# A change to a kernel

A Trainium2 kernel in raw Bass. Each change is traced through the code before it is run; then its result is given, and at the end why.

## The inputs

From the reference program:

~~~python
D_MODEL = 1024
BATCH = 1
SEQ = 256
DEPTH = 2
N_MIXERS = 2
N_SSD_LAYERS = (DEPTH + 1) // 2
N_HGRN_LAYERS = DEPTH // 2
NORM_EPS = 1e-6
SSD_EXPAND = 2
SSD_D_INNER = SSD_EXPAND * D_MODEL
SSD_HEAD_DIM = 64
SSD_N_HEADS = SSD_D_INNER // SSD_HEAD_DIM
SSD_N_GROUPS = 4
SSD_HEADS_PER_GROUP = SSD_N_HEADS // SSD_N_GROUPS
SSD_D_STATE = 128
SSD_CONV_WIDTH = 4
SSD_CONV_DIM = SSD_D_INNER + 2 * SSD_N_GROUPS * SSD_D_STATE
SSD_IN_DIM = SSD_D_INNER + SSD_CONV_DIM + SSD_N_HEADS
SSD_NORM_GROUP = SSD_D_INNER // SSD_N_GROUPS
SSD_CHUNK = 128
HGRN_EXPAND = 128
HGRN_N_HEADS = D_MODEL // HGRN_EXPAND
HGRN_K_DIM = HGRN_EXPAND
HGRN_V_DIM = D_MODEL // HGRN_N_HEADS
HGRN_FORGET_DIM = HGRN_N_HEADS * HGRN_K_DIM
HGRN_IN_DIM = 2 * HGRN_FORGET_DIM + 2 * D_MODEL
HGRN_CHUNK = 64
PEER_N_KEYS = 128
PEER_N_EXPERTS = PEER_N_KEYS * PEER_N_KEYS
PEER_N_HEADS = 8
PEER_D_QUERY = 256
PEER_D_HALF = PEER_D_QUERY // 2
PEER_TOPK = 16
PEER_TOKEN_BLOCK = 128
~~~

The reference program's inputs, by name, type and shape:

~~~text
x: float32 [1, 256, 1024]
mix_norm_g: float32 [2, 1024]
ffn_norm_g: float32 [2, 1024]
final_norm_g: float32 [1024]
ssd_w_in: float32 [1, 1024, 5152]
ssd_conv_w: float32 [1, 4, 3072]
ssd_conv_b: float32 [1, 3072]
ssd_dt_bias: float32 [1, 32]
ssd_a_log: float32 [1, 32]
ssd_d_skip: float32 [1, 32]
ssd_norm_g: float32 [1, 2048]
ssd_w_out: float32 [1, 2048, 1024]
hgrn_w_in: float32 [1, 1024, 4096]
hgrn_lb_logits: float32 [2, 1024]
hgrn_norm_g: float32 [1, 128]
hgrn_w_out: float32 [1, 1024, 1024]
peer_w_query: float32 [2, 1024, 2048]
peer_sub_keys: float32 [2, 8, 2, 128, 128]
peer_u: float32 [2, 16384, 1024]
peer_v: float32 [2, 16384, 1024]
~~~

## The kernel

This version passes the check below. Parts that the changes do not touch are left out, as marked.

~~~python
from contextlib import ExitStack
import concourse.bass as bass
from concourse import mybir
F32 = mybir.dt.float32
F32R = mybir.dt.float32r
U32 = mybir.dt.uint32
ALU = mybir.AluOpType
ACT = mybir.ActivationFunctionType
AX = mybir.AxisListType
P = 128
D = 1024
KC = D // P
T = 256
NB = T // P
TILE = KC * P
EPS = 1e-6
SSD_TILES = 40
CONV = 24
XT = 16
HEADS = 32
GROUPS = 4
HGRN_HEADS = 8
HCHUNK = 64
PH = 8
KEYS = 128
TOPK = 16
RAW = 4
SPL = 4
BANKS = 4
STREAM = [("ssd_in", SSD_TILES), ("ssd_out", 16), ("q0", 16), ("u0", 128), ("v0", 128),
          ("hgrn_in", 32), ("hgrn_out", 8), ("q1", 16), ("u1", 128), ("v1", 128)]
FIRST, POOL_LO, DVE_LO = {}, {}, {}
EVAC = {}
# ... lines 34 to 42 left out
COUNT = dict(STREAM)
STAGES = [n for n, _ in STREAM]
PAR = {}
# ... lines 46 to 50 left out
NPAR = _at
LEVELS = [1, 2, 4, 8, 16, 32, 64]
CON = {"ident": 0, "iota": 1, "tri": 2, "lev": 3}
NCON = 3 + len(LEVELS)
IN_STREAM = 3
ACTS = {"ssd_in": 1, "y0": 2, "y1": 3, "q0": 4, "hgrn_in": 5, "hgrn_out": 6, "q1": 7}
SCRATCH0 = 72
def trunk(nc, x_t, par, con, w_dt, weights, sub_keys, out_t):
    ctx = ExitStack()
    def sb(name, shape, dt=F32):
        return ctx.enter_context(nc.sbuf_tensor(name, shape, dt))
    def sem(name):
        return ctx.enter_context(nc.semaphore(name))
    with ctx:
# ... lines 65 to 74 left out
        ones = sb("ones", [P, P])
# ... lines 76 to 81 left out
        var = sb("var", [P, T])
# ... lines 83 to 87 left out
        bank = [ctx.enter_context(nc.psum_tensor(f"bank{i}", [P, 512], F32)) for i in range(8)]
        flat = big[:, :, :].rearrange("p a b -> p (a b)")
        def work(at, n, m=1):
            v = flat[:, at:at + n]
            return v if m == 1 else v.rearrange("p (m n) -> p m n", m=m)
        def par_at(name, i=0, rows=P):
            a = PAR[name][0] + i
            return pars[0:rows, a:a + 1]
        def acc(m):
            return bank[4 + m // 2][:, (m % 2) * T:(m % 2 + 1) * T]
        raw_in = [sem(f"raw_in{r}") for r in range(RAW)]
        hi_done = sem("hi_done")
        lo_pool = sem("lo_pool")
        lo_dve = sem("lo_dve")
        mm_done = sem("mm_done")
        evac = sem("evac")
        x_in = sem("x_in")
        par_in = sem("par_in")
        tri_in = sem("tri_in")
        lev_in = sem("lev_in")
        keys_in = sem("keys_in")
        stored = sem("stored")
        ones_set = sem("ones_set")
        sq_done = sem("sq_done")
        ms_done = sem("ms_done")
        var_done = sem("var_done")
        sd_done = sem("sd_done")
        hn_done = sem("hn_done")
        hhi_done = sem("hhi_done")
        hlo_done = sem("hlo_done")
        x_done = sem("x_done")
        own = sem("own")
        pads = sem("pads")
        conv_step = sem("conv_step")
        conv_act = sem("conv_act")
# ... lines 123 to 185 left out
        sq = work(0, 2048, KC)
        hn = work(2048, 2048, KC)
        zs = work(0, 4096, XT)
        xc = work(4096, 6144, CONV)
        pad = work(10240, CONV * (T + 3), CONV)
# ... lines 191 to 236 left out
        def level_bank(n, b):
            return bank[4 * (n % 2 if n > IN_STREAM else 1) + b]
        lst = small
        def rounds(eng, name, body, first=True, last=False):
            n = COUNT[name] // RAW
            a, b = int(first), n - int(last)
            if first:
                body(0)
            if b > a:
                with eng.Fori(a, b) as i:
                    body(i)
            if last:
                body(n - 1)
        block = ctx.enter_context(nc.Block())
        @block.sync
        def _(sp):
            sp.dma_start(pars[:, :], par).then_inc(par_in, 16)
            sp.dma_start(x[:, :, :], x_t).then_inc(x_in, 16)
            sp.dma_start(ident[:, :], con[CON["ident"]]).then_inc(par_in, 16)
            sp.dma_start(iota[:, :], con[CON["iota"]]).then_inc(par_in, 16)
            sp.dma_start(wdt[:, :, :], w_dt).then_inc(par_in, 16)
            sp.dma_start(tri, con[CON["tri"]]).then_inc(tri_in, 16)
            def load(name, i, r, before):
                if before is not None:
                    lo, count = before
                    sp.wait_ge(lo, count)
                sp.dma_start(raw[:, r, :, :], weights[name][RAW * i + r]
                             .rearrange("p (k c) -> p k c", k=KC)).then_inc(raw_in[r], 16)
            prev = None
            for name in STAGES:
                v = name[0] == "v"
                lo, at = (lo_dve, DVE_LO) if v else (lo_pool, POOL_LO)
                if name in ("q0", "q1"):
                    sp.wait_ge(hlo_done, 2 * ACTS["y1" if name == "q0" else "hgrn_out"])
                    sp.dma_start(sk, sub_keys[int(name[1])]).then_inc(keys_in, 16)
                def body(i):
                    for r in range(RAW):
                        if isinstance(i, int) and i == 0:
                            before = None
                            if prev is not None:
                                plo, pat = (lo_dve, DVE_LO) if prev[0] == "v" else (lo_pool, POOL_LO)
                                before = plo, pat[prev] + COUNT[prev] - RAW + r + 1
                        else:
                            before = lo, at[name] + RAW * i + r - RAW + 1
                        load(name, i, r, before)
                if name == "hgrn_in":
                    body(0)
                    sp.wait_ge(x_done, 2)
                    sp.dma_start(lev, con[CON["lev"]:NCON].rearrange("n p q -> p n q")).then_inc(lev_in, 16)
                    with sp.Fori(1, COUNT[name] // RAW) as i:
                        body(i)
                else:
                    rounds(sp, name, body)
                prev = name
            for e in range(2):
                ks = slice(4 * e, 4 * e + 4)
                sp.wait_ge(hn_done, 9 + e)
                sp.dma_start(out_t[:, ks, :], hn[:, ks, :]).then_inc(stored, 16)
            sp.wait_ge(stored, 32)
        @block.gpsimd
        def _(pool):
            nc.gpsimd.memset(pad[:, :, 0:3], 0.0).then_inc(pads, 1)
            def lo(name, i, r):
                g = FIRST[name] + RAW * i + r
                pool.wait_ge(hi_done, g + 1)
                nc.gpsimd.tensor_tensor(wlo[:, r, :, :], raw[:, r, :, :], whi[:, r, :, :].bitcast(F32),
                                        ALU.subtract).then_inc(lo_pool, 1)
            def los(name, a=0):
                with pool.Fori(a, COUNT[name] // RAW) as i:
                    for r in range(RAW):
                        lo(name, i, r)
            for layer in range(2):
                if layer == 0:
                    los("ssd_in")
                    los("ssd_out")
                else:
                    for r in range(RAW):
                        lo("hgrn_in", 0, r)
                    pool.wait_ge(x_done, 2)
                    nc.gpsimd.memset(reset, 1.0).then_inc(hset, 1)
                    nc.gpsimd.memset(att, 0.0).then_inc(hset, 1)
                    pool.wait_ge(hset, 2)
                    nc.gpsimd.memset(reset.rearrange("p h (c l) -> p (h c) l", l=HCHUNK)[:, :, 0:1],
                                     0.0).then_inc(hset, 1)
                    los("hgrn_in", 1)
                    los("hgrn_out")
                los(f"q{layer}")
                los(f"u{layer}")
                pool.wait_ge(lt_v, layer + 1)
                def differences(i):
                    for q in range(4):
                        if not (isinstance(i, int) and i == 0 and layer == 0):
                            pool.wait_ge(ohb_done, 64 * layer + 4 * i + q - 3)
                        n = 4 * i + q
                        nc.gpsimd.tensor_tensor(
                            dif[q], iota[:, :].unsqueeze(1).to_broadcast([P, 5, P]),
                            fives[:, bass.ds(n, 1), :].rearrange("p a b -> p (a b)").unsqueeze(2)
                            .to_broadcast([P, 5, P]), ALU.subtract).then_inc(dif_done, 1)
                differences(0)
                with pool.Fori(1, 16) as i:
                    differences(i)
                name = f"v{layer}"
                def c_lo(i):
                    for r in range(RAW):
                        j = RAW * i + r
                        pool.wait_ge(chi, 128 * layer + j + 1)
                        nc.gpsimd.tensor_tensor(hlo[:, r, :], big[:, bass.ds(j, 1), :].rearrange("p a b -> p (a b)"),
                                                hhi[:, r, :].bitcast(F32), ALU.subtract).then_inc(clo, 1)
                with pool.Fori(0, 32) as i:
                    c_lo(i)
        @block.scalar
        def _(act):
            def hi(g, r):
                act.wait_ge(raw_in[r], 16 * (g // RAW + 1) if isinstance(g, int) else 4 * (g - r) + 16)
                if not isinstance(g, int) or g >= SPL:
                    act.wait_ge(mm_done, g - SPL + 1)
                nc.scalar.activation(whi[:, r, :, :], raw[:, r, :, :], ACT.Copy).then_inc(hi_done, 1)
            def stream(name, out, a=0, b=None, last=False):
                def body(i, end=False):
                    for r in range(RAW):
                        g = FIRST[name] + RAW * i + r
                        if not end or r < 2:
                            hi(g + 2, (r + 2) % RAW)
                        out(RAW * i + r, r, g)
                b = COUNT[name] // RAW if b is None else b
                if a == 0 and name == "ssd_in" or b - a == 1:
                    body(a)
                    a += 1
                if b - int(last) > a:
                    with act.Fori(a, b - int(last)) as i:
                        body(i)
                if last:
                    body(b - 1, end=True)
            def copy_to(dst):
                def out(t, r, g):
                    act.wait_ge(mm_done, g + 1)
                    nc.scalar.activation(dst(t), bank[r][:, 0:T], ACT.Copy).then_inc(evac, 1)
                return out
            def col(t):
                return big[:, bass.ds(t, 1), :].rearrange("p a b -> p (a b)")
            def norm(n, ready, value):
                nc.scalar.preload_act_table(ACT.Sqrt)
                act.wait_ge(ready, value)
                nc.scalar.activation(sq, x[:, :, :], ACT.Square).then_inc(sq_done, 1)
                act.wait_ge(var_done, n + 1)
                nc.scalar.activation(rstd[:, :], var[:, :], ACT.Sqrt).then_inc(sd_done, 1)
            def acts_hi(src, ready, *values):
                for e in range(2):
                    act.wait_ge(ready, values[e])
                    nc.scalar.activation(hhi[:, 4 * e:4 * e + 4, :], src[:, 4 * e:4 * e + 4, :],
                                         ACT.Copy).then_inc(hhi_done, 1)
            hi(0, 0)
            hi(1, 1)
            norm(0, x_in, 16)
            acts_hi(hn, hn_done, 1, 2)
            act.wait_ge(par_in, 64)
            act.wait_ge(dt_v, 1)
            nc.scalar.activation(small[0:HEADS, 1, :], small[0:HEADS, 1, :], ACT.Exp).then_inc(dt_a, 1)
            nc.scalar.activation(aexp[:, :], par_at("a_log", 0, HEADS), ACT.Exp).then_inc(dt_a, 1)
            act.wait_ge(lb_v, 1)
            nc.scalar.activation(lbt[:, 0:2, :], lbt[:, 0:2, :], ACT.Exp).then_inc(lb_a, 1)
            act.wait_ge(dt_v, 2)
            nc.scalar.activation(small[0:HEADS, 3, :], small[0:HEADS, 2, :], ACT.Ln).then_inc(dt_a, 1)
            act.wait_ge(dt_v, 3)
            nc.scalar.activation(small[0:HEADS, 3, 0:P], small[0:HEADS, 3, 0:P], ACT.Exp).then_inc(dt_a, 1)
            nc.scalar.preload_act_table(ACT.Silu)
            def to_pad(t):
                return pad[:, bass.ds(t, 1), 3:T + 3].rearrange("p a b -> p (a b)")
            def conv_silu(i):
                act.wait_ge(conv_step, 16 * i + 16)
                v = xc[:, bass.ds(4 * i, 4), :]
                nc.scalar.activation(v, v, ACT.Silu).then_inc(conv_act, 1)
            stream("ssd_in", copy_to(to_pad), 0, CONV // RAW)
            for q in range(CONV // 4 - 2):
                conv_silu(q)
            stream("ssd_in", copy_to(lambda t: col(t - CONV)), CONV // RAW)
            for q in range(CONV // 4 - 2, CONV // 4):
                conv_silu(q)
            act.wait_ge(evac, SSD_TILES)
            nc.scalar.activation(zs, zs, ACT.Silu).then_inc(z_act, 1)
            for q in range(HEADS // 2):
                act.wait_ge(seg_v, q + 1)
# ... lines 419 to 426 left out
            for g in range(GROUPS):
                nc.scalar.activation(state[:, g, :], bank[4 + g][:, :], ACT.Copy).then_inc(st_a, 1)
            nc.scalar.preload_act_table(ACT.Sqrt)
            def y_square(g):
                act.wait_ge(y_v, g + 1)
                nc.scalar.activation(ysquare[g], xc[:, 4 * g:4 * g + 4, :], ACT.Square).then_inc(ysq, 1)
            def y_root(e):
                act.wait_ge(yvar, e + 1)
                v = yvars[:, 2 * e:2 * e + 2, :]
                nc.scalar.activation(v, v, ACT.Sqrt).then_inc(ysd, 1)
            def out_hi(i):
                for r in range(RAW):
                    hi(FIRST["ssd_out"] + RAW * i + r + 2, (r + 2) % RAW)
            for g in range(3):
                y_square(g)
            y_root(0)
            acts_hi(xc[:, 0:KC, :], yn, 1, 2)
            y_square(3)
            out_hi(0)
            y_root(1)
            out_hi(1)
            act.wait_ge(mm_done, FIRST["ssd_out"] + KC)
            acts_hi(xc[:, KC:XT, :], yn, 3, 4)
            with act.Fori(2, 4) as i:
                out_hi(i)
            for layer in range(2):
                if layer == 1:
                    norm(2, x_done, 2)
                    acts_hi(hn, hn_done, 5, 6)
                    def level(n):
                        act.wait_ge(lev_v, n + 1)
                        nc.scalar.activation(ebuf[n % 2], ebuf[n % 2], ACT.Exp).then_inc(lev_a, 1)
                    nc.scalar.preload_act_table(ACT.Sigmoid)
                    stream("hgrn_in", copy_to(col), 0, 3)
                    act.wait_ge(evac, EVAC["hgrn_in"] + KC)
                    nc.scalar.activation(sig, fr, ACT.Sigmoid).then_inc(hg_a, 1)
                    nc.scalar.activation(kr, fr, ACT.Sigmoid, scale=-1.0).then_inc(hg_a, 1)
                    stream("hgrn_in", copy_to(col), 3, 4)
                    nc.scalar.preload_act_table_set("natural_log_exp_and_others")
                    act.wait_ge(hg_v, 1)
# ... lines 467 to 475 left out
                    for n in range(IN_STREAM, len(LEVELS) + 1):
                        level(n)
                    act.wait_ge(evac, EVAC["hgrn_out"])
                    nc.scalar.activation(gr, gr, ACT.Silu).then_inc(hg_a, 1)
                    nc.scalar.preload_act_table(ACT.Sqrt)
                    act.wait_ge(lev_mm, len(LEVELS) + 2)
# ... lines 482 to 486 left out
                    for b in range(4):
                        act.wait_ge(o_mm, b + 1)
                        nc.scalar.activation(osquare[:, 2 * b:2 * b + 2, :],
                                             bank[b][:, :].rearrange("p (h l) -> p h l", h=2),
                                             ACT.Square).then_inc(osq, 1)
                    act.wait_ge(ovar, 1)
                    nc.scalar.activation(oroot, oroot, ACT.Sqrt).then_inc(osd, 1)
                    acts_hi(on_t, on, 2, 4)
                    with act.Fori(0, 2) as i:
                        for r in range(RAW):
                            hi(FIRST["hgrn_out"] + RAW * i + r + 2, (r + 2) % RAW)
                if layer == 0:
                    norm(1, x_done, 1)
                else:
                    norm(3, evac, EVAC["q1"])
                acts_hi(hn, hn_done, 4 * layer + 3, 4 * layer + 4)
                stream(f"q{layer}", copy_to(lambda t: col(t + SCRATCH0)))
                for n in range(2 * 4):
                    act.wait_ge(sc_mm, 8 * layer + n + 1)
                    b, m = divmod(n, 4)
                    nc.scalar.activation(sc[:, b, 4 * m:4 * m + 4, :],
                                         bank[4 + n % 4][:, :].rearrange("p (m k) -> p m k", m=4),
                                         ACT.Copy).then_inc(sc_a, 1)
                nc.scalar.preload_act_table(ACT.Gelu)
                def gelu(t, r, g):
                    act.wait_ge(mm_done, g + 1)
                    nc.scalar.activation(col(t), bank[r][:, 0:T], ACT.Gelu).then_inc(evac, 1)
                stream(f"u{layer}", gelu, 0, SCRATCH0 // RAW)
                act.wait_ge(lists, 2 * layer + 2)
                stream(f"u{layer}", gelu, SCRATCH0 // RAW)
                nc.scalar.activation(lst[:, 2, :], lst[:, 2, :], ACT.Exp).then_inc(gexp, 1)
                def square(n, q):
                    act.wait_ge(dif_done, n + 1)
                    v = dif[q]
                    nc.scalar.activation(v, v.bitcast(F32), ACT.Square).then_inc(dif_sq, 1)
                def one_hots(i, last=False):
                    first = isinstance(i, int) and i == 0 and layer == 0
                    for q in range(4):
# ... lines 525 to 534 left out
                        nc.scalar.activation(oha[:, q % 2, 3, :], v[:, 4, :].bitcast(F32), ACT.Relu,
                                             bias=picks[:, 1, bass.ds(16 * i + 4 * q + 3, 1)],
                                             scale=neg_gate[:, bass.ds(4 * i + q, 1)]).then_inc(ohb_done, 1)
                square(64 * layer, 0)
                one_hots(0)
# ... lines 540 to 542 left out
                def c_hi(j, r):
                    nc.scalar.activation(hhi[:, r, :], col(j), ACT.Copy).then_inc(chi, 1)
# ... lines 545 to 548 left out
                def v_round(i, end=False):
                    for r in range(RAW):
                        g = FIRST[name] + RAW * i + r
                        last = layer == 1
                        if not (end and r >= 2 and last):
                            hi(g + 2, (r + 2) % RAW)
                        if not (end and r >= 2):
                            act.wait_ge(mm_done, g + 2 - RAW + 1)
                            c_hi(RAW * i + r + 2, (r + 2) % RAW)
                with act.Fori(0, COUNT[name] // RAW - 1) as i:
                    v_round(i)
                v_round(COUNT[name] // RAW - 1, end=True)
            norm(4, x_done, 3)
        @block.tensor
        def _(pe):
            def split(out, r, start, stop, **kw):
                n = 0
                for k in range(KC):
                    for w, h in ((whi, hhi), (whi, hlo), (wlo, hhi)):
                        ins = nc.tensor.matmul(out, w[:, r, k, :], h[:, k, :], start=start and n == 0,
                                               stop=stop and n == 3 * KC - 1, **kw)
                        n += 1
                return ins
            def tile_ready(name, i, r):
                g = FIRST[name] + RAW * i + r
                pe.wait_ge(hi_done, g + 1)
                if name[0] == "v":
                    pe.wait_ge(lo_dve, DVE_LO[name] + RAW * i + r + 1)
                else:
                    pe.wait_ge(lo_pool, POOL_LO[name] + RAW * i + r + 1)
            def project(name, a=0, b=None):
                def body(i):
                    for r in range(RAW):
                        tile_ready(name, i, r)
                        e = EVAC[name] + RAW * i + r
                        if not isinstance(e, int) or e >= BANKS:
                            pe.wait_ge(evac, e - BANKS + 1)
                        split(bank[r][:, 0:T], r, True, True).then_inc(mm_done, 1)
                b = COUNT[name] // RAW if b is None else b
                if EVAC[name] == 0 or b - a == 1:
                    body(a)
                    a += 1
                if b > a:
                    with pe.Fori(a, b) as i:
                        body(i)
            def clear():
                for b in range(4, 8):
                    nc.tensor.matmul(bank[b][:, :], zero[:, 0:P], zero[:, :], start=True, stop=True,
                                     skip_group_check=True)
            def acts(name):
                pe.wait_ge(hhi_done, 2 * ACTS[name])
                pe.wait_ge(hlo_done, 2 * ACTS[name])
            def norm(n):
                pe.wait_ge(sq_done, n + 1)
                for k in range(KC):
                    ins = nc.tensor.matmul(bank[7][:, 0:T], ones[:, :], sq[:, k, :], start=k == 0,
                                           stop=k == KC - 1)
                ins.then_inc(ms_done, 1)
            pe.wait_ge(ones_set, 2)
            norm(0)
            pe.wait_ge(hn_done, 2)
            pe.wait_ge(par_in, 64)
            for k in range(KC):
                ins = nc.tensor.matmul(bank[4][0:HEADS, 0:T], wdt[:, k, :], hn[:, k, :], start=k == 0,
                                       stop=k == KC - 1)
            ins.then_inc(dt_mm, 1)
            acts("ssd_in")
            project("ssd_in")
            pe.wait_ge(dt_v, 4)
            idn = ident[0:HEADS, 0:HEADS]
            for n, (slot, c) in enumerate([(6, 0), (6, 1), (7, 0), (7, 1), (3, 0)]):
                ins = nc.tensor.transpose(bank[4][:, T + HEADS * n:T + HEADS * (n + 1)],
                                          small[0:HEADS, slot, c * P:(c + 1) * P], idn)
            ins.then_inc(tok_mm, 1)
            pe.wait_ge(conv_act, CONV // 4)
            pe.wait_ge(evac, SSD_TILES)
            for n in range(8):
                c, q = divmod(n, 4)
# ... lines 627 to 664 left out
            def y_tiles(a, b):
                for n in range(a, b):
                    if n % 2 == 0:
                        pe.wait_ge(dec_v, 3 * (n // 2) + 3)
                    for e in range(2):
                        m = 2 * n + e
                        for hh in range(2):
                            h = 2 * m + hh
                            rows = slice(64 * hh, 64 * hh + 64)
                            for c in range(NB):
                                out = bank[n][rows, e * T + c * P:e * T + (c + 1) * P]
                                ins = nc.tensor.matmul(out, xdt[:, c, 64 * h:64 * h + 64], decay[:, c, h, :],
                                                       start=True, stop=c == 0)
                                if c == 1:
                                    hg = 64 * (h % 8)
                                    ins = nc.tensor.matmul(out, state[:, h // 8, hg:hg + 64], cexp[:, h, :],
                                                           start=False, stop=True)
                    ins.then_inc(y_mm, 1)
            def y_means(e):
                for g in range(2 * e, 2 * e + 2):
                    pe.wait_ge(ysq, g + 1)
                    for m in range(4):
                        ins = nc.tensor.matmul(bank[e][:, (g % 2) * T:(g % 2 + 1) * T], ones[:, :],
                                               ysquare[g][:, m, :], start=m == 0, stop=m == 3)
                ins.then_inc(yms, 1)
            def accumulate(i):
                for r in range(RAW):
                    m = RAW * (i % 2) + r
                    tile_ready("ssd_out", i, r)
                    split(acc(m), r, False, True, skip_group_check=True).then_inc(mm_done, 1)
            y_tiles(0, 6)
            y_means(0)
            y_tiles(6, 8)
            pe.wait_ge(y_v, 4)
            clear()
            acts("y0")
            accumulate(0)
            y_means(1)
            accumulate(1)
            acts("y1")
            accumulate(2)
            accumulate(3)
            for layer in range(2):
                if layer == 1:
                    norm(2)
                    acts("hgrn_in")
                    def level(n):
                        if n == 0:
                            pe.wait_ge(hg_v, 3)
                            kk, qq = kr, qr
                        else:
                            pe.wait_ge(lev_q, n)
                            kk = qq = ebuf[(n - 1) % 2]
                        if 1 <= n <= IN_STREAM:
                            pe.wait_ge(att_v, 4 * n)
                        elif n > IN_STREAM + 1:
                            pe.wait_ge(att_v, 4 * (n - 1))
                        for b in range(4):
                            if n == len(LEVELS) + 1 and b >= 2:
                                break
                            for m in range(4):
                                if n <= len(LEVELS):
                                    h, blk = divmod(4 * b + m, 2)
                                    ks = qs = slice(blk * P, (blk + 1) * P)
                                else:
                                    h, ks, qs = 4 * b + m, slice(0, P), slice(P, T)
                                ins = nc.tensor.matmul(level_bank(n, b)[:, P * m:P * (m + 1)],
                                                       kk[:, h, ks], qq[:, h, qs], start=True, stop=True)
                        ins.then_inc(lev_mm, 1)
                    project("hgrn_in", 0, 5)
                    for n in range(IN_STREAM):
                        level(n)
                        project("hgrn_in", 5 + n, 6 + n)
                    pe.wait_ge(evac, EVAC["hgrn_out"])
                    for n in range(4):
                        b, part = divmod(n, 2)
# ... lines 741 to 779 left out
                pe.wait_ge(keys_in, 16 * layer + 16)
                pe.wait_ge(evac, EVAC[f"u{layer}"])
                for n in range(8):
                    if n >= 4:
# ... lines 784 to 798 left out
                ins.then_inc(lt_mm, 1)
                pe.wait_ge(evac, EVAC[f"u{layer}"] + 128)
                def gates(i):
                    for q in range(4):
                        n = 64 * layer + 4 * i + q
                        pe.wait_ge(oha_done, n + 1)
                        pe.wait_ge(ohb_done, n + 1)
                        if not (isinstance(i, int) and i == 0 and layer == 0):
                            pe.wait_ge(gated, n - 3)
                        for t in range(4):
                            ins = nc.tensor.matmul(bank[q][:, P * t:P * (t + 1)], oha[:, q % 2, t, :],
                                                   ohb[q][:, t, :].bitcast(F32), start=True, stop=True)
                        ins.then_inc(gate_mm, 1)
# ... lines 812 to 817 left out
                def contract(i):
                    for r in range(RAW):
                        tile_ready(name, i, r)
                        pe.wait_ge(chi, 128 * layer + RAW * i + r + 1)
                        pe.wait_ge(clo, 128 * layer + RAW * i + r + 1)
                        for m in range(KC):
                            for w, h in ((whi, hhi), (whi, hlo), (wlo, hhi)):
                                ins = nc.tensor.matmul(acc(m), w[:, r, m, :], h[:, r, :], start=False,
                                                       stop=True, skip_group_check=True)
                        ins.then_inc(mm_done, 1)
                with pe.Fori(0, 32) as i:
                    contract(i)
            norm(4)
        @block.vector
        def _(dve):
            count = [0]
            def step(ins):
                count[0] += 1
                ins.then_inc(own, 1)
                dve.wait_ge(own, count[0])
            def norm(n, split=True):
                dve.wait_ge(ms_done, n + 1)
                nc.vector.tensor_scalar(var[:, :], bank[7][:, 0:T], EPS, None, ALU.add).then_inc(var_done, 1)
                dve.wait_ge(sd_done, n + 1)
                step(nc.vector.reciprocal(rstd[:, :], rstd[:, :]))
                for k in range(KC):
                    ins = nc.vector.scalar_tensor_tensor(out=hn[:, k, :], in0=x[:, k, :],
                                                         scalar=par_at("norm_g", n * KC + k),
                                                         in1=rstd[:, :], op0=ALU.mult, op1=ALU.mult)
                    if k % 4 == 3:
                        ins.then_inc(hn_done, 1)
            def acts_lo(src, value):
                for e in range(2):
                    ks = slice(4 * e, 4 * e + 4)
                    dve.wait_ge(hhi_done, 2 * value - 1 + e)
                    nc.vector.tensor_tensor(hlo[:, ks, :], src[:, ks, :], hhi[:, ks, :].bitcast(F32),
                                            ALU.subtract).then_inc(hlo_done, 1)
            def add_acc(value):
                dve.wait_ge(mm_done, value)
                for b in range(4):
                    v = x[:, 2 * b:2 * b + 2, :]
                    ins = nc.vector.tensor_tensor(v, v, bank[4 + b][:, :].rearrange("p (m t) -> p m t", m=2),
                                                  ALU.add)
                ins.then_inc(x_done, 1)
            nc.vector.memset(ones[:, :], 1.0 / D).then_inc(ones_set, 1)
            nc.vector.memset(zero[:, :], 0.0).then_inc(ones_set, 1)
            step(nc.vector.memset(mean[:, :], 0.0))
            at = HGRN_HEADS - 1
            nc.vector.memset(mean[:, at:at + 1], 1.0 / P).then_inc(ones_set, 1)
            dve.wait_ge(par_in, 64)
            a = PAR["lb"][0]
            lg = pars[:, a:a + 2 * KC].rearrange("p (l k) -> p l k", l=2)
            step(nc.vector.tensor_tensor(lbt[:, 2, :], lg[:, 0, :], lg[:, 1, :], ALU.max))
            nc.vector.tensor_tensor(lbt[:, 0:2, :], lg, lbt[:, 2:3, :].to_broadcast([P, 2, KC]),
                                    ALU.subtract).then_inc(lb_v, 1)
            norm(0)
            dve.wait_ge(dt_mm, 1)
            sm = lambda i: small[0:HEADS, i, :]
            v, u, w, t3, d, z, dt, acs = (sm(i) for i in range(8))
            step(nc.vector.tensor_scalar(v, bank[4][0:HEADS, 0:T], par_at("dt_bias", 0, HEADS), None, ALU.add))
            step(nc.vector.tensor_scalar(u, v, -1.0, None, ALU.mult))
            nc.vector.tensor_tensor(u, u, v, ALU.min).then_inc(dt_v, 1)
            acts_lo(hn, ACTS["ssd_in"])
            dve.wait_ge(dt_a, 2)
            nc.vector.tensor_scalar(w, u, 1.0, None, ALU.add).then_inc(dt_v, 1)
            dve.wait_ge(dt_v, 2)
            step(nc.vector.tensor_scalar(d, w, -1.0, None, ALU.add))
            step(nc.vector.tensor_scalar(z, d, 0.0, None, ALU.is_equal))
            step(nc.vector.tensor_tensor(d, d, z, ALU.add))
            step(nc.vector.reciprocal(d, d))
            step(nc.vector.tensor_tensor(z, z, u, ALU.mult))
            dve.wait_ge(dt_a, 3)
            step(nc.vector.tensor_tensor(t3, t3, u, ALU.mult))
            step(nc.vector.tensor_tensor(t3, t3, d, ALU.mult))
            step(nc.vector.tensor_tensor(t3, t3, z, ALU.add))
            step(nc.vector.scalar_tensor_tensor(out=dt, in0=v, scalar=0.0, in1=t3, op0=ALU.max, op1=ALU.add))
            step(nc.vector.tensor_scalar(d, dt, aexp[:, :], -1.0, ALU.mult, ALU.mult))
            step(nc.vector.memset(z, 1.0))
            step(nc.vector.memset(z.rearrange("p (c l) -> p c l", l=P)[:, :, 0:1], 0.0))
            step(nc.vector.tensor_tensor_scan(acs, z, d, 0.0, ALU.mult, ALU.add))
            nc.vector.tensor_scalar(t3[:, 0:P], acs[:, 0:P], -1.0, acs[:, P - 1:P], ALU.mult,
                                    ALU.add).then_inc(dt_v, 1)
            dve.wait_ge(dt_a, 4)
            nc.vector.tensor_tensor(t3[:, 0:P], t3[:, 0:P], dt[:, 0:P], ALU.mult).then_inc(dt_v, 1)
# ... lines 902 to 910 left out
            for i in range(CONV // 4):
                dve.wait_ge(evac, 4 * i + 4)
                for tap in range(4):
                    if tap:
                        dve.wait_ge(conv_step, 16 * i + 4 * tap)
                    for m in range(4 * i, 4 * i + 4):
                        src = pad[:, m, 3 - tap:3 - tap + T]
# ... lines 918 to 921 left out
                        else:
                            ins = nc.vector.scalar_tensor_tensor(out=xc[:, m, :], in0=src, scalar=cw,
                                                                 in1=xc[:, m, :], op0=ALU.mult, op1=ALU.add)
                        ins.then_inc(conv_step, 1)
            dve.wait_ge(tok_mm, 1)
            nc.vector.tensor_copy(tok5, bank[4][:, T:T + 5 * HEADS].rearrange("p (n h) -> p n h", n=5)) \
# ... lines 928 to 983 left out
            def y_vars(e):
                dve.wait_ge(yms, e + 1)
                nc.vector.tensor_scalar(yvars[:, 2 * e:2 * e + 2, :], bank[e][:, :].rearrange("p (g t) -> p g t", g=2),
                                        float(D) / 512, EPS, ALU.mult, ALU.add).then_inc(yvar, 1)
            def y_norm(e):
                dve.wait_ge(ysd, e + 1)
                v = yvars[:, 2 * e:2 * e + 2, :]
                step(nc.vector.reciprocal(v, v))
                for m in range(KC * e, KC * e + KC):
                    ins = nc.vector.scalar_tensor_tensor(out=xc[:, m, :], in0=xc[:, m, :],
                                                         scalar=par_at("ssd_g", m), in1=yvars[:, m // 4, :],
                                                         op0=ALU.mult, op1=ALU.mult)
                    if m % 4 == 3:
                        ins.then_inc(yn, 1)
# ... lines 998 to 1006 left out
            for layer in range(2):
                if layer == 1:
# ... lines 1009 to 1021 left out
                    nc.vector.tensor_tensor_scan(bc.rearrange("p h l -> p (h l)"),
                                                 reset.rearrange("p h l -> p (h l)"),
                                                 fr.rearrange("p h l -> p (h l)"), 0.0,
                                                 ALU.mult, ALU.add).then_inc(hg_v, 1)
                    dve.wait_ge(hg_v, 3)
                    dve.wait_ge(lev_in, 16)
                    def halves(v, m):
                        w = v.rearrange("p h l -> p (h l)").rearrange("p (n l) -> p n l", l=2 * m)
                        return w[:, :, 0:m], w[:, :, m:2 * m]
# ... lines 1031 to 1057 left out
                    def factors(n):
                        dve.wait_ge(lev_a, n + 1)
                        m = LEVELS[n] if n < len(LEVELS) else P
                        (el, eu), (kl, _), (_, qu) = (halves(v, m) for v in (ebuf[n % 2], kr, qr))
                        nc.vector.tensor_tensor(eu, eu, qu, ALU.mult)
                        nc.vector.tensor_tensor(el, el, kl, ALU.mult).then_inc(lev_q, 1)
                    def merge(n):
                        mask = ident[:, :] if n == 0 else lev[:, n - 1, :]
                        dve.wait_ge(lev_mm, n + 1)
                        if n:
                            dve.wait_ge(att_v, 4 * n)
                        for b in range(4):
                            nc.vector.copy_predicated(
                                att[:, 4 * b:4 * b + 4, :],
                                mask.bitcast(U32).unsqueeze(1).to_broadcast([P, 4, P]),
                                level_bank(n, b)[:, :].rearrange("p (m l) -> p m l", m=4)) \
                                .then_inc(att_v, 1)
# ... lines 1075 to 1088 left out
                    dve.wait_ge(oms, 1)
                    nc.vector.tensor_scalar(oroot, bank[4][0:HGRN_HEADS, 0:T], EPS, None, ALU.add).then_inc(ovar, 1)
                    dve.wait_ge(osd, 1)
                    nc.vector.reciprocal(oroot, oroot).then_inc(orec, 1)
# ... lines 1093 to 1098 left out
                    for m in range(KC):
                        dve.wait_ge(mm_done, FIRST["hgrn_out"] + m + 1)
                        nc.vector.tensor_tensor(x[:, m, :], x[:, m, :], bank[m % BANKS][:, 0:T],
                                                ALU.add).then_inc(evac, 1)
                    dve.wait_ge(evac, EVAC["q1"])
                norm(1 + 2 * layer)
                acts_lo(hn, ACTS[f"q{layer}"])
                tc = [0]
                def own_step(ins, before=[0]):
                    tc[0] += 1
                    ins.then_inc(tk, 1)
                def settle():
                    dve.wait_ge(tk, tk_base + tc[0])
                tk_base = layer * TK_STEPS
                def top16(values, indices, src, spare):
                    n = range(len(src))
                    for i in n:
# ... lines 1116 to 1181 left out
                def multiply(grp, b):
                    dve.wait_ge(gate_mm, 64 * layer + grp + 1)
                    v = big[:, :, bass.ds(4 * grp, 4)]
                    nc.vector.tensor_tensor(v, v, bank[b][:, :].rearrange("p (n j) -> p j n", n=4),
                                            ALU.mult).then_inc(gated, 1)
                def gates(i):
                    first = isinstance(i, int) and i == 0
                    for q in range(4):
# ... lines 1190 to 1197 left out
                        if not (first and q == 0):
                            multiply(4 * i + q - 1, (q + 3) % 4)
                dve.wait_ge(evac, EVAC[f"u{layer}"] + 128)
                gates(0)
                with dve.Fori(1, 16) as i:
# ... lines 1203 to 1212 left out
TK_STEPS = NB * (PH * (2 * 5 + 1 + 5) + 4 + 2 * 3 + 1)
def kernel(**inputs):
# ... lines 1215 to 1218 left out
    def tiles(w):
        k, n = w.shape
        v = w.reshape(k // D, KC, P, n // P, P).transpose(3, 0, 2, 1, 4)
        return v.reshape(n // P, k // D, P, TILE)
    def column(v):
        return v.reshape(-1, P).T
    def rows(v):
        return np.concatenate([v, np.zeros(P - v.shape[0], v.dtype)])[:, None]
# ... lines 1227 to 1229 left out
        "ssd_in": tiles(np.concatenate([w_in[:, d_in:d_in + n_conv], w_in[:, :d_in]], axis=1))[:, 0],
# ... lines 1231 to 1262 left out
    ap = {k: nc.dram_tensor(k, v.shape, F32, kind="ExternalInput").ap() for k, v in arrays.items()}
    out = nc.dram_tensor("out_t", (P, KC, T), F32, kind="ExternalOutput").ap()
# ... lines 1265 to 1270 left out
~~~

## The check

Each version is built for the chip and then run in the instruction-level simulator with its race detector on. The run must end, and the outputs must be finite and agree with the reference within bounds. A version can fail by a data race, a semaphore race, a deadlock, NaN or inf, wrong values, a read of memory that it has not written, or a refusal by the build. The simulator fills memory that was never written with NaN and refuses most reads of bytes that still belong to an earlier tile.

## Change 1, to the kernel above

~~~diff
--- before.py
+++ after.py
@@ -95,6 +95,8 @@
             return pars[0:rows, a:a + 1]
         def acc(m):
             return bank[4 + m // 2][:, (m % 2) * T:(m % 2 + 1) * T]
+        def norm_bank(n):
+            return bank[7 if n == 3 else 3][:, 0:T]
         raw_in = [sem(f"raw_in{r}") for r in range(RAW)]
         hi_done = sem("hi_done")
         lo_pool = sem("lo_pool")
@@ -250,8 +252,8 @@
         block = ctx.enter_context(nc.Block())
         @block.sync
         def _(sp):
+            sp.dma_start(x[:, :, :], x_t).then_inc(x_in, 16)
             sp.dma_start(pars[:, :], par).then_inc(par_in, 16)
-            sp.dma_start(x[:, :, :], x_t).then_inc(x_in, 16)
             sp.dma_start(ident[:, :], con[CON["ident"]]).then_inc(par_in, 16)
             sp.dma_start(iota[:, :], con[CON["iota"]]).then_inc(par_in, 16)
             sp.dma_start(wdt[:, :, :], w_dt).then_inc(par_in, 16)
@@ -281,7 +283,7 @@
                         load(name, i, r, before)
                 if name == "hgrn_in":
                     body(0)
-                    sp.wait_ge(x_done, 2)
+                    sp.wait_ge(x_done, 8)
                     sp.dma_start(lev, con[CON["lev"]:NCON].rearrange("n p q -> p n q")).then_inc(lev_in, 16)
                     with sp.Fori(1, COUNT[name] // RAW) as i:
                         body(i)
@@ -312,7 +314,7 @@
                 else:
                     for r in range(RAW):
                         lo("hgrn_in", 0, r)
-                    pool.wait_ge(x_done, 2)
+                    pool.wait_ge(x_done, 8)
                     nc.gpsimd.memset(reset, 1.0).then_inc(hset, 1)
                     nc.gpsimd.memset(att, 0.0).then_inc(hset, 1)
                     pool.wait_ge(hset, 2)
@@ -374,10 +376,11 @@
                 return out
             def col(t):
                 return big[:, bass.ds(t, 1), :].rearrange("p a b -> p (a b)")
-            def norm(n, ready, value):
-                nc.scalar.preload_act_table(ACT.Sqrt)
-                act.wait_ge(ready, value)
-                nc.scalar.activation(sq, x[:, :, :], ACT.Square).then_inc(sq_done, 1)
+            def norm(n, ready, values):
+                for b in range(4):
+                    act.wait_ge(ready, values[b])
+                    nc.scalar.activation(sq[:, 2 * b:2 * b + 2, :], x[:, 2 * b:2 * b + 2, :],
+                                         ACT.Square).then_inc(sq_done, 1)
                 act.wait_ge(var_done, n + 1)
                 nc.scalar.activation(rstd[:, :], var[:, :], ACT.Sqrt).then_inc(sd_done, 1)
             def acts_hi(src, ready, *values):
@@ -385,28 +388,33 @@
                     act.wait_ge(ready, values[e])
                     nc.scalar.activation(hhi[:, 4 * e:4 * e + 4, :], src[:, 4 * e:4 * e + 4, :],
                                          ACT.Copy).then_inc(hhi_done, 1)
+            nc.scalar.preload_act_table(ACT.Sqrt)
             hi(0, 0)
             hi(1, 1)
-            norm(0, x_in, 16)
+            norm(0, x_in, [16] * 4)
             acts_hi(hn, hn_done, 1, 2)
+            def to_pad(t):
+                return pad[:, bass.ds(t, 1), 3:T + 3].rearrange("p a b -> p (a b)")
+            def conv_silu(i):
+                act.wait_ge(conv_step, 16 * i + 16)
+                v = xc[:, bass.ds(4 * i, 4), :]
+                nc.scalar.activation(v, v, ACT.Silu).then_inc(conv_act, 1)
+            stream("ssd_in", copy_to(to_pad), 0, 1)
+            nc.scalar.preload_act_table_set("natural_log_exp_and_others")
             act.wait_ge(par_in, 64)
             act.wait_ge(dt_v, 1)
             nc.scalar.activation(small[0:HEADS, 1, :], small[0:HEADS, 1, :], ACT.Exp).then_inc(dt_a, 1)
             nc.scalar.activation(aexp[:, :], par_at("a_log", 0, HEADS), ACT.Exp).then_inc(dt_a, 1)
             act.wait_ge(lb_v, 1)
             nc.scalar.activation(lbt[:, 0:2, :], lbt[:, 0:2, :], ACT.Exp).then_inc(lb_a, 1)
+            stream("ssd_in", copy_to(to_pad), 1, 2)
             act.wait_ge(dt_v, 2)
             nc.scalar.activation(small[0:HEADS, 3, :], small[0:HEADS, 2, :], ACT.Ln).then_inc(dt_a, 1)
+            stream("ssd_in", copy_to(to_pad), 2, 3)
             act.wait_ge(dt_v, 3)
             nc.scalar.activation(small[0:HEADS, 3, 0:P], small[0:HEADS, 3, 0:P], ACT.Exp).then_inc(dt_a, 1)
             nc.scalar.preload_act_table(ACT.Silu)
-            def to_pad(t):
-                return pad[:, bass.ds(t, 1), 3:T + 3].rearrange("p a b -> p (a b)")
-            def conv_silu(i):
-                act.wait_ge(conv_step, 16 * i + 16)
-                v = xc[:, bass.ds(4 * i, 4), :]
-                nc.scalar.activation(v, v, ACT.Silu).then_inc(conv_act, 1)
-            stream("ssd_in", copy_to(to_pad), 0, CONV // RAW)
+            stream("ssd_in", copy_to(to_pad), 3, CONV // RAW)
             for q in range(CONV // 4 - 2):
                 conv_silu(q)
             stream("ssd_in", copy_to(lambda t: col(t - CONV)), CONV // RAW)
@@ -434,16 +442,17 @@
                 act.wait_ge(yvar, e + 1)
                 v = yvars[:, 2 * e:2 * e + 2, :]
                 nc.scalar.activation(v, v, ACT.Sqrt).then_inc(ysd, 1)
-            def out_hi(i):
-                for r in range(RAW):
+            def out_hi(i, rs=range(RAW)):
+                for r in rs:
                     hi(FIRST["ssd_out"] + RAW * i + r + 2, (r + 2) % RAW)
             for g in range(3):
                 y_square(g)
             y_root(0)
             acts_hi(xc[:, 0:KC, :], yn, 1, 2)
             y_square(3)
-            out_hi(0)
+            out_hi(0, range(2))
             y_root(1)
+            out_hi(0, range(2, RAW))
             out_hi(1)
             act.wait_ge(mm_done, FIRST["ssd_out"] + KC)
             acts_hi(xc[:, KC:XT, :], yn, 3, 4)
@@ -451,7 +460,8 @@
                 out_hi(i)
             for layer in range(2):
                 if layer == 1:
-                    norm(2, x_done, 2)
+                    nc.scalar.preload_act_table(ACT.Sqrt)
+                    norm(2, x_done, range(5, 9))
                     acts_hi(hn, hn_done, 5, 6)
                     def level(n):
                         act.wait_ge(lev_v, n + 1)
@@ -495,10 +505,11 @@
                     with act.Fori(0, 2) as i:
                         for r in range(RAW):
                             hi(FIRST["hgrn_out"] + RAW * i + r + 2, (r + 2) % RAW)
+                nc.scalar.preload_act_table(ACT.Sqrt)
                 if layer == 0:
-                    norm(1, x_done, 1)
+                    norm(1, x_done, range(1, 5))
                 else:
-                    norm(3, evac, EVAC["q1"])
+                    norm(3, evac, [EVAC["q1"] - KC + 2 * b + 2 for b in range(4)])
                 acts_hi(hn, hn_done, 4 * layer + 3, 4 * layer + 4)
                 stream(f"q{layer}", copy_to(lambda t: col(t + SCRATCH0)))
                 for n in range(2 * 4):
@@ -558,7 +569,8 @@
                 with act.Fori(0, COUNT[name] // RAW - 1) as i:
                     v_round(i)
                 v_round(COUNT[name] // RAW - 1, end=True)
-            norm(4, x_done, 3)
+            nc.scalar.preload_act_table(ACT.Sqrt)
+            norm(4, x_done, range(9, 13))
         @block.tensor
         def _(pe):
             def split(out, r, start, stop, **kw):
@@ -585,7 +597,7 @@
                             pe.wait_ge(evac, e - BANKS + 1)
                         split(bank[r][:, 0:T], r, True, True).then_inc(mm_done, 1)
                 b = COUNT[name] // RAW if b is None else b
-                if EVAC[name] == 0 or b - a == 1:
+                if EVAC[name] + a == 0 or b - a == 1:
                     body(a)
                     a += 1
                 if b > a:
@@ -599,21 +611,23 @@
                 pe.wait_ge(hhi_done, 2 * ACTS[name])
                 pe.wait_ge(hlo_done, 2 * ACTS[name])
             def norm(n):
-                pe.wait_ge(sq_done, n + 1)
                 for k in range(KC):
-                    ins = nc.tensor.matmul(bank[7][:, 0:T], ones[:, :], sq[:, k, :], start=k == 0,
+                    if k % 2 == 0:
+                        pe.wait_ge(sq_done, 4 * n + k // 2 + 1)
+                    ins = nc.tensor.matmul(norm_bank(n), ones[:, :], sq[:, k, :], start=k == 0,
                                            stop=k == KC - 1)
                 ins.then_inc(ms_done, 1)
             pe.wait_ge(ones_set, 2)
             norm(0)
+            acts("ssd_in")
+            project("ssd_in", 0, 1)
             pe.wait_ge(hn_done, 2)
             pe.wait_ge(par_in, 64)
             for k in range(KC):
                 ins = nc.tensor.matmul(bank[4][0:HEADS, 0:T], wdt[:, k, :], hn[:, k, :], start=k == 0,
                                        stop=k == KC - 1)
             ins.then_inc(dt_mm, 1)
-            acts("ssd_in")
-            project("ssd_in")
+            project("ssd_in", 1)
             pe.wait_ge(dt_v, 4)
             idn = ident[0:HEADS, 0:HEADS]
             for n, (slot, c) in enumerate([(6, 0), (6, 1), (7, 0), (7, 1), (3, 0)]):
@@ -687,8 +701,8 @@
                         ins = nc.tensor.matmul(bank[e][:, (g % 2) * T:(g % 2 + 1) * T], ones[:, :],
                                                ysquare[g][:, m, :], start=m == 0, stop=m == 3)
                 ins.then_inc(yms, 1)
-            def accumulate(i):
-                for r in range(RAW):
+            def accumulate(i, rs=range(RAW)):
+                for r in rs:
                     m = RAW * (i % 2) + r
                     tile_ready("ssd_out", i, r)
                     split(acc(m), r, False, True, skip_group_check=True).then_inc(mm_done, 1)
@@ -698,8 +712,9 @@
             pe.wait_ge(y_v, 4)
             clear()
             acts("y0")
-            accumulate(0)
+            accumulate(0, range(1))
             y_means(1)
+            accumulate(0, range(1, RAW))
             accumulate(1)
             acts("y1")
             accumulate(2)
@@ -837,7 +852,7 @@
                 dve.wait_ge(own, count[0])
             def norm(n, split=True):
                 dve.wait_ge(ms_done, n + 1)
-                nc.vector.tensor_scalar(var[:, :], bank[7][:, 0:T], EPS, None, ALU.add).then_inc(var_done, 1)
+                nc.vector.tensor_scalar(var[:, :], norm_bank(n), EPS, None, ALU.add).then_inc(var_done, 1)
                 dve.wait_ge(sd_done, n + 1)
                 step(nc.vector.reciprocal(rstd[:, :], rstd[:, :]))
                 for k in range(KC):
@@ -856,9 +871,8 @@
                 dve.wait_ge(mm_done, value)
                 for b in range(4):
                     v = x[:, 2 * b:2 * b + 2, :]
-                    ins = nc.vector.tensor_tensor(v, v, bank[4 + b][:, :].rearrange("p (m t) -> p m t", m=2),
-                                                  ALU.add)
-                ins.then_inc(x_done, 1)
+                    nc.vector.tensor_tensor(v, v, bank[4 + b][:, :].rearrange("p (m t) -> p m t", m=2),
+                                            ALU.add).then_inc(x_done, 1)
             nc.vector.memset(ones[:, :], 1.0 / D).then_inc(ones_set, 1)
             nc.vector.memset(zero[:, :], 0.0).then_inc(ones_set, 1)
             step(nc.vector.memset(mean[:, :], 0.0))
@@ -871,13 +885,13 @@
             nc.vector.tensor_tensor(lbt[:, 0:2, :], lg, lbt[:, 2:3, :].to_broadcast([P, 2, KC]),
                                     ALU.subtract).then_inc(lb_v, 1)
             norm(0)
+            acts_lo(hn, ACTS["ssd_in"])
             dve.wait_ge(dt_mm, 1)
             sm = lambda i: small[0:HEADS, i, :]
             v, u, w, t3, d, z, dt, acs = (sm(i) for i in range(8))
             step(nc.vector.tensor_scalar(v, bank[4][0:HEADS, 0:T], par_at("dt_bias", 0, HEADS), None, ALU.add))
             step(nc.vector.tensor_scalar(u, v, -1.0, None, ALU.mult))
             nc.vector.tensor_tensor(u, u, v, ALU.min).then_inc(dt_v, 1)
-            acts_lo(hn, ACTS["ssd_in"])
             dve.wait_ge(dt_a, 2)
             nc.vector.tensor_scalar(w, u, 1.0, None, ALU.add).then_inc(dt_v, 1)
             dve.wait_ge(dt_v, 2)
~~~

### Trace

1. Hunks in order.
   - `norm_bank(n)`: bank 7 for n=3, else bank 3.
   - SP: x is loaded before pars.
   - SP and Pool: `x_done` waits go from 2 to 8.
   - ACT `norm`: four Squares, four `sq_done` increments, a list of values; the Sqrt preload moves outside.
   - ACT start: `ssd_in` rounds 0, 1, 2 interleaved with the dt Exp/Ln steps.
   - `out_hi(0)` is split around `y_root(1)`.
   - Norms 1, 2, 3, 4 get new values.
   - PE `project`: condition `EVAC[name] + a == 0`.
   - PE `norm`: a wait per two k.
   - PE: `ssd_in` round 0 runs before the dt matmul.
   - PE: `accumulate(0)` is split around `y_means(1)`.
   - DVE: `norm` reads `norm_bank(n)`, `add_acc` increments `x_done` four times, and `acts_lo` moves before the dt chain.

2. Loads. `par_in` still collects pars, ident, iota and w_dt, 4 x 16 = 64, and every printed waiter wants all 64. `x_in` has its own semaphore. DVE waits `par_in` 64 before `norm(0)` reads `norm_g`. Order among the DMAs carries nothing.

3. `x_done` totals. `add_acc` gives 4 per call: 1-4 after ssd_out, 5-8 after v0, 9-12 after v1. ACT waits `range(1, 5)`, `range(5, 9)`, `range(9, 13)`; value 4c+b+1 matches the add of x columns 2b, 2b+1. SP and Pool wait 8, the last add after v0, which is what the old 2 meant. All printed waits are converted.

4. `sq_done` totals. Norm n ends at 4n+4. PE waits `4 * n + k // 2 + 1` at k=0,2,4,6: n=0 gives 1..4, n=2 gives 9..12, n=4 gives 17..20. Each covers sq columns k, k+1. ACT is strict FIFO, so the counts name their instructions.

5. Can the earlier Squares overwrite bytes of `big` still in use? sq is `work(0, 2048)`. Norm 1 starts after the first add, behind `dve.wait_ge(mm_done, value)`. The call's value is unprinted, but the accumulators need every ssd_out tile. zs was consumed before the y matmul operands existed. Norm 2 sits behind v0's last `mm_done`, which needs `clo`, hence Pool's reads of `big`. Norm 3 starts at `EVAC["q1"] - 8 + 2`: hgrn_out tiles 0 and 1 were added, so their matmuls ran, and those required both halves of hhi and hlo, hence the reads of `on_t`. Remaining hgrn_out matmuls read only whi, wlo, hhi, hlo.

6. Norm 3 values: b=0..3 gives E-6, E-4, E-2, E with E=`EVAC["q1"]`. DVE increments once per m, so E-8+2b+2 follows m=2b+1. Could ACT's own `evac` increments fill in? Its q1 copies come after this norm on the same queue, so only DVE can meet them.

7. Bank 3, norm 0. PE writes it, DVE reads it into var, and ssd_in tile 3 writes it next. Tile 3 stands behind `acts("ssd_in")`: `hlo_done` 2 follows hn, which follows the read. Ordered.

8. Bank 3, norm 1. Previous contents are y tiles, group 1. PE passed `pe.wait_ge(y_v, 4)` before `clear()`. DVE may still be adding banks 5-7 while PE writes bank 3; those are distinct banks, and the PSUM section of the Trainium skill says different banks do not collide. With the old bank 7 the same early start would have collided; the move removes that.

9. Bank 3, norms 2 and 4. The gates leave products in banks 0-3, read by `multiply`. Each multiply touches four positions in every column of `big`, so a correct `c_hi` of any column needs all 16 multiplies of the layer; its gating wait is among unprinted lines near 545. Contract needs `chi`, and the norm needs the adds that follow contract. The adds also follow the multiplies on DVE, so `x_done` covers the read directly.

10. Bank 7, norm 3. DVE adds read `bank[m % BANKS]`, 0-3, so bank 3 would collide at m=7 with an early norm; bank 7 does not. Its last reads are DVE's, ahead of the hgrn_out adds on DVE's queue, and the first `sq_done` of this norm depends on two of those adds. Closed.

11. After norm 1, q0's tile 3 rewrites bank 3 behind `acts("q0")`, which follows DVE's read. After norm 2, hgrn_in does the same. The norms open with start at k=0 and close at k=7, so no accumulation group is left open.

12. Start-up deadlock? PE: norm 0, then tiles 0-3. Round 0 makes body(0), integers, no `evac` wait. ACT: hi 0, hi 1, norm, acts_hi, then r=0: hi 2, copy at `mm_done` 1; r=1: hi 3, copy at 2; r=2: hi 4 wants `mm_done` 1; r=3: hi 5 wants 2. Pool's lo g wants `hi_done` g+1. DVE does `acts_lo` at once after norm, so `hlo_done` 2 does not depend on `dt_mm`. With `acts_lo` left behind `dt_mm` this order would have cycled; the diff moved it.

13. Then PE runs the dt matmul into bank 4 and DVE makes u (`dt_v` 1). ACT does two Exps (`dt_a` 2), lbt, round 1 with g=4..7: hi 6..9, copies at `mm_done` 5..8. PE's `Fori(1, 10)` waits `evac` 4i+r-3: 1 at tile 4, already reached. Ln waits `dt_v` 2, which needs only `dt_a` 2. Round 2 covers g=8..11. The last Exp waits `dt_v` 3, which needs Ln at `dt_a` 3. Then `Fori(3, 6)` covers tiles 12..23. No ACT wait here needs the conv loop, so no cycle. Tiles 24-39 follow as before.

14. Is hn still whole for the delayed dt matmul? hn is floats 2048-4095, pad starts at 10240. zs copies into hn's range begin with tile 32 and need `mm_done` 33, later in PE order than the dt matmul; matmuls complete in program order. sq is not rewritten meanwhile.

15. `acts_lo` reads hn right after DVE wrote it. The skill's Vector page warns that same-engine read-after-write needs a semaphore. `dve.wait_ge(hhi_done, 1)` follows ACT's `hn_done` 1 wait, and 2 follows `hn_done` 2, so each half is ordered through ACT.

16. `project` condition: `project("ssd_in", 1)` has 0+1 != 0, so it loops from 1. With a=0 and nonzero EVAC, other calls behave as before; `5 + n` calls have b-a=1.

17. Y section, F=40. hi 40 and 41 were issued in the ssd_in stream. PE tile 40 needs hi 40 and `acts("y0")`. ACT hi 42 and 43 want `mm_done` 39 and 40, met. `y_root(1)` wants `yvar` 2, from `y_means(1)`, which PE reaches after tile 40 alone; `ysq` 4 comes from `y_square(3)` ahead of all that. Then hi 44 wants 41 (tile 40) and hi 45 wants 42 (tile 41, whose hi 41 is done). Rounds continue. `y_means(1)` uses bank 1, outside accumulators 4-7. DVE lines 998-1006 are unprinted, but `accumulate(0)` already required y0 before `y_means(1)`.

18. Table preloads: Sqrt precedes each norm; the log/exp set precedes Exp and Ln; Silu follows the last Exp. Square and Copy are cheap entries, and the tables page says the back end places needed loads.

19. Weighing: no fault found. The riskiest new access is norm 0's bank 3 followed by tile 3, closed by `pe.wait_ge(hlo_done, 2 * ACTS[name])`; next the early Squares of norm 3, closed by the `evac` chain. Unprinted lines touching `x_done` or `sq_done` are the remaining doubt. The forecast is a pass.

Verdict before the run: it passes the check (chance of passing: 88 in 100).

### Result

The version passed the check.

## Why change 1 passed

A near version failed with a data race:

~~~text
PsumBankConflict: PSUM bank conflict (core 0): PE WRITE(bank7) and the earlier DVE READ(bank7) both use PSUM bank 7, partitions 0-31, and nothing orders them: the earlier instruction is DVE instruction #279 and engine PE is only synchronized with DVE instructions through #276.
Prior Instruction I-6038 : DVE TensorTensor out=[dt.float32@x_set+1536:[[2048, 128], [1, 512]]] in=[dt.float32@x_set+1536:[[2048, 128], [1, 512]], dt.float32@bank7_set:[[512, 128], [1, 512]]] op=AluOpType.add  update:S[x_done]++1
[cut]
~~~

From that version to this one:

~~~diff
--- before.py
+++ after.py
@@ -96,4 +96,6 @@
         def acc(m):
             return bank[4 + m // 2][:, (m % 2) * T:(m % 2 + 1) * T]
+        def norm_bank(n):
+            return bank[7 if n == 3 else 3][:, 0:T]
         raw_in = [sem(f"raw_in{r}") for r in range(RAW)]
         hi_done = sem("hi_done")
@@ -613,5 +615,5 @@
                     if k % 2 == 0:
                         pe.wait_ge(sq_done, 4 * n + k // 2 + 1)
-                    ins = nc.tensor.matmul(bank[7][:, 0:T], ones[:, :], sq[:, k, :], start=k == 0,
+                    ins = nc.tensor.matmul(norm_bank(n), ones[:, :], sq[:, k, :], start=k == 0,
                                            stop=k == KC - 1)
                 ins.then_inc(ms_done, 1)
@@ -851,5 +853,5 @@
             def norm(n, split=True):
                 dve.wait_ge(ms_done, n + 1)
-                nc.vector.tensor_scalar(var[:, :], bank[7][:, 0:T], EPS, None, ALU.add).then_inc(var_done, 1)
+                nc.vector.tensor_scalar(var[:, :], norm_bank(n), EPS, None, ALU.add).then_inc(var_done, 1)
                 dve.wait_ge(sd_done, n + 1)
                 step(nc.vector.reciprocal(rstd[:, :], rstd[:, :]))
~~~

The most fragile place is the norm now started in parts. `add_acc` increments `x_done` after each of four adds that read `bank[4 + b]`. ACT squares x columns 0 and 1 at the first increment, and PE starts its norm matmul at the first `sq_done`. At that moment DVE may still be reading banks 5, 6 and 7.

`return bank[7 if n == 3 else 3][:, 0:T]` keeps this right, because norms 1, 2 and 4 then write bank 3, which `add_acc` never reads.

The near version wrote `bank[7][:, 0:T]`. Its message names a DVE add on `bank7_set` with `update:S[x_done]++1`, instruction #279, while PE was synchronized only through #276. Those numbers fit the fourth and first adds, and norm 1 is the likely one. The deciding rule comes from the message: accesses by two engines to one bank and quadrant need an order. The PSUM page states the same hazard for the chip.

Norm 3 follows adds that read `bank[m % BANKS]`, banks 0 to 3, so it keeps bank 7. With bank 3 it could start before the read at m=7 (not run).

The earlier kernel also used bank 7. Its single `x_done` increment sat on the last add, so PE started after all four.

The trace in hindsight. The forecast was right. Step 8 decided it, naming the bank 7 collision that the near run shows, and step 10 explained the exception for norm 3.

Step 9 is false in "all 16 multiplies of the layer". Sixteen rounds of four groups make 64, as `64 * layer + grp + 1` shows.

Step 5's "zs was consumed before the y matmul operands existed" has no printed support. Step 9 leaned on an unprinted gating wait, and step 11 on an unprinted `acts("q0")`. The pass settles, for the simulator, the doubt over unprinted users of `x_done` and `sq_done`.

To carry over. When one completion increment is split so that a consumer can start after the first part, check that the PSUM bank the consumer chain writes is not one the remaining parts still read, separately for each call that has a different producer.
